# A change to a kernel

A Trainium2 kernel in raw Bass. Each change is traced through the code before it is run; then its result is given, and at the end why.

## The inputs

From the reference program:

~~~python
D_MODEL = 1024
BATCH = 1
SEQ = 128
DEPTH = 4
DEC_BATCH = 1
DEC_SEQ = 128
PAST_LEN = 128
GRID_W = 64
N_MIXERS = 3
N_A = (DEPTH + 2) // 3
N_B = (DEPTH + 1) // 3
N_C = DEPTH // 3
NORM_EPS = 1e-6
D_FF = 256 * ((8 * D_MODEL // 3 + 255) // 256)
FFN_CONV = 3
ML_D_IN = 2 * D_MODEL
ML_HEADS = 4
ML_DK = ML_D_IN // (2 * ML_HEADS)
ML_DV = ML_D_IN // ML_HEADS
ML_CONV = 3
ML_CHUNK = 128
HEAD_DIM = 64
SWA_HEADS = D_MODEL // HEAD_DIM
SWA_KV = SWA_HEADS // 4
SWA_WINDOW = 128
Q_BLOCK = 128
ROPE_BASE = 10000.0
NA_HEADS = D_MODEL // HEAD_DIM
NA_KH = 8
NA_KW = 16
NEG_INF = -1e30
kernel_name = 'hybrid_mlstm_swa_natten_diffusion_step'
~~~

The reference program's inputs, by name, type and shape:

~~~text
x_prompt: float32 [1, 128, 1024]
x_sample: float32 [1, 128, 1024]
state_mlstm_C: float32 [1, 2, 2, 4, 256, 512]
state_mlstm_n: float32 [1, 2, 2, 4, 256]
state_mlstm_m: float32 [1, 2, 2, 4]
cache_swa_k: float32 [1, 1, 4, 128, 64]
cache_swa_v: float32 [1, 1, 4, 128, 64]
cache_na_k: float32 [1, 1, 16, 128, 64]
cache_na_v: float32 [1, 1, 16, 128, 64]
c: float32 [1, 1024]
c_ctx: float32 [1024]
ada_w: float32 [4, 1024, 6144]
ada_b: float32 [4, 6144]
norm_w: float32 [4, 2, 1024]
final_norm_w: float32 [1024]
ffn_w_up: float32 [4, 1024, 5632]
ffn_conv_w: float32 [4, 3, 5632]
ffn_conv_b: float32 [4, 5632]
ffn_w_down: float32 [4, 2816, 1024]
ml_w_up: float32 [2, 1024, 4096]
ml_conv_w: float32 [2, 3, 2048]
ml_conv_b: float32 [2, 2048]
ml_w_qk: float32 [2, 2048, 2048]
ml_w_v: float32 [2, 2048, 2048]
ml_w_gate: float32 [2, 2048, 16]
ml_b_gate: float32 [2, 16]
ml_norm_w: float32 [2, 2048]
ml_skip: float32 [2, 2048]
ml_w_down: float32 [2, 2048, 1024]
swa_w_qkv: float32 [1, 1024, 1536]
swa_sink: float32 [1, 16]
swa_w_o: float32 [1, 1024, 1024]
na_w_qkv: float32 [1, 1024, 3072]
na_rpb: float32 [1, 16, 15, 31]
na_w_o: float32 [1, 1024, 1024]
~~~

## The kernel

This version passes the check below. Parts that the changes do not touch are left out, as marked.

~~~python
import numpy as np
import concourse.bass as bass
import concourse.mybir as mybir
F32 = mybir.dt.float32
F32R = mybir.dt.float32r
ALU = mybir.AluOpType
ACT = mybir.ActivationFunctionType
AX_X = mybir.AxisListType.X
P = 128
D = 1024
DEPTH = 4
T = 128
NS = 2
TOK = NS * T
KD = D // P
# ... lines 16 to 20 left out
MH = 4
DK = DIN // (2 * MH)
DV = DIN // MH
HD = 64
NH = D // HD
# ... lines 26 to 44 left out
COL = {}
# ... lines 46 to 120 left out
def unit(u, nk):
    if nk == KD and u < 4 * nk:
        half, rest = divmod(u, 2 * nk)
        pair, rest = divmod(rest, nk)
        return pair, half * nk // 2 + rest // 2, rest % 2
    pair, rest = divmod(u, 2 * nk)
# ... lines 127 to 129 left out
def units(w, t):
    out = []
    for u in range(16 * t, 16 * t + 16):
        pair, k, rest = unit(u, w.shape[0] // P)
# ... lines 134 to 136 left out
def host_tile(tile, w):
    kind, i = tile[0], tile[1]
    j = ML_INDEX.get(i, 0)
    if kind == "ada":
        p, k = divmod(tile[2], ADA_PHASE)
        rows = w["ada_w"][i][k * P:(k + 1) * P]
# ... lines 143 to 167 left out
HEAD_ORDER = [4 * g + p // 2 + 2 * (p % 2) for g in range(NH // 4) for p in range(4)]
# ... lines 169 to 176 left out
    def put(name, a, rows=P):
# ... lines 178 to 230 left out
def build(nc, io):
    base = (nc.sbuf_base + 63) // 64 * 64
    KB = 1024
    def sb(name, cols, dt, at, rows=P):
# ... lines 235 to 269 left out
    RB = sb("RB", 2 * TOK, F32, rW)
    RBW = sb("RBW", T, F32, rW + 2 * KB)
# ... lines 272 to 277 left out
    vrow = sb("vrow", NS * D, F32, rA + 16 * KB)
# ... lines 279 to 282 left out
    cache = sb("cache", 2 * D, F32, rB + 20 * KB)
    Ea = [sb("Ea0", 4 * T, F32, rA + 24 * KB), sb("Ea1", 4 * TOK, F32, rB + 28 * KB)]
    Sa = sb("Sa", 4 * TOK, F32, rX)
    PTa = [sb("PTa0", 4 * T, F32, rT + 8 * KB), sb("PTa1", 4 * TOK, F32, rX + 4 * KB)]
    O_hi = sb("O_hi", KD * TOK, F32R, rW)
    O_lo = sb("O_lo", KD * TOK, F32R, rA)
# ... lines 289 to 291 left out
    at = 192 * KB
    def small_sb(name, cols, dt=F32, rows=P):
        nonlocal at
        t = sb(name, cols, dt, at, rows)
# ... lines 296 to 317 left out
    last_e = small_sb("last_e", 2 * MH)
# ... lines 319 to 321 left out
    sums = small_sb("sums", 4)
# ... lines 323 to 326 left out
    ps = [nc.alloc_psum_tensor(f"ps{b}", [P, 512], F32) for b in range(8)]
    ACC, UP, ADA_PS, MISC = ps[0:4], ps[4:6], ps[6], ps[7]
    SCORES = (UP[1], MISC)
    def sc(name, k=0, n=1, rows=P, r0=0):
        return small[r0:r0 + rows, COL[name] + k:COL[name] + k + n]
    ident = small[:, COL["ident"]:COL["ident"] + P]
    def v3(ap, b):
        return ap.rearrange("p (a b) -> p a b", b=b)
    names = """raw0 raw1 raw2 raw3 hi_done lo_done half_used
# ... lines 336 to 346 left out
        s_mm nm_done exp_done esink_in esink_done rsum_done pn_done pt_mm pt_a pt_d o_mm o_hi o_lo
        yt_mm yrow_a yrow_d y_landed""".split()
    S = {n: nc.alloc_semaphore(n) for n in names}
# ... lines 350 to 363 left out
    def split_lo(dve, n):
# ... lines 365 to 367 left out
        for h in range(2):
            m = 2 * n + h
            dve.wait_ge(S["hi_done"], m + 1)
            dve.tensor_tensor(spl_lo[m % SPL][:, :], raw[r % RAW][:, h * HALF:(h + 1) * HALF],
                              spl_hi[m % SPL][:, :].bitcast(F32), ALU.subtract).then_inc(S["lo_done"], 1)
    def tile_used(eng, n):
        eng.wait_ge(S["half_used"], 2 * n + 2)
    def pair_used(eng, n0, nk, pair):
        eng.wait_ge(S["half_used"], 2 * n0 + -(-pair_end(pair, nk) // 8))
    def ends_pair(nk, t):
        return [p for p in range(4) if -(-pair_end(p, nk) // 16) == t + 1]
# ... lines 379 to 394 stand in the diff
        def __call__(self, ins):
            ins.then_inc(self.sem, 1)
            self.n += 1
        def wait(self):
            self.eng.wait_ge(self.sem, self.n)
    with nc.Block() as block:
        @block.sync
# ... lines 402 to 412 left out
        def _(pe):
            def weights_stationary(n, chunk, k0, bank, first, last, norm=None):
                for h in range(2):
                    m = 2 * n + h
                    pe.wait_ge(S["lo_done"], m + 1)
                    if norm is not None:
                        pe.wait_ge(S["h_done"], 4 * norm + 2 * h + 2)
                    for b in range(2):
                        for k in range(4):
                            c = slice(k * 256 + b * P, k * 256 + b * P + P)
# ... lines 423 to 427 left out
                            pe.matmul(out, w_hi, x_hi, start=st, stop=False, skip_group_check=True)
                            pe.matmul(out, w_hi, x_lo, start=False, stop=False, skip_group_check=True)
                            mm = pe.matmul(out, w_lo, x_hi, start=False, stop=en, skip_group_check=True)
                    mm.then_inc(S["half_used"], 1)
            def rows_stationary(n, chunk, first, last):
                for h in range(2):
                    m = 2 * n + h
                    pe.wait_ge(S["lo_done"], m + 1)
                    for s in range(NS):
                        a_hi, a_lo = chunk(h, s)
                        for a, parts in ((a_hi, (spl_hi, spl_lo)), (a_lo, (spl_hi,))):
                            for w in parts:
                                for c in range(2):
                                    st = first and h == 0 and a is a_hi and w is spl_hi
                                    en = last and h == 1 and a is a_lo
                                    mm = pe.matmul(ACC[2 * s + c][:, :], a, w[m % SPL][:, c * 512:(c + 1) * 512], start=st,
                                                   stop=en, skip_group_check=True)
                    mm.then_inc(S["half_used"], 1)
            def half_rows(tile, banks, h_base=None):
                t = tile[-1]
                for h in range(2):
                    m = 2 * INDEX[tile] + h
                    pe.wait_ge(S["lo_done"], m + 1)
                    if h_base is not None:
                        pe.wait_ge(S["h_done"], h_base + 2 * t + h + 1)
                    for k in range(2):
                        for s in range(NS):
                            a_hi, a_lo = both(H_hi, H_lo)(4 * t + 2 * h + k, s)
                            for a, w in ((a_hi, spl_hi), (a_hi, spl_lo), (a_lo, spl_hi)):
                                mm = pe.matmul(banks[s][:, :], a, w[m % SPL][:, k * 512:(k + 1) * 512],
                                               start=t == h == k == 0 and a is a_hi and w is spl_hi,
                                               stop=t == h == k == 1 and a is a_lo, skip_group_check=True)
                    mm.then_inc(S["half_used"], 1)
            def project(n0, t, nk, chunk, ready=None, halves=(0, 1)):
                for h in halves:
                    m = 2 * (n0 + t) + h
                    pe.wait_ge(S["lo_done"], m + 1)
                    if ready is not None:
                        ready(2 * t + h)
                    for c in range(8):
                        pair, k, o = unit(16 * t + 8 * h + c, nk)
                        w_hi, w_lo = (w[m % SPL][:, c * P:(c + 1) * P] for w in (spl_hi, spl_lo))
                        x_hi, x_lo = chunk(k)
                        out = ACC[pair][:, o * TOK:(o + 1) * TOK]
                        st, en = k == 0 and o == 0, k == nk - 1 and o == 1
                        pe.matmul(out, w_hi, x_hi, start=st, stop=False, skip_group_check=True)
                        pe.matmul(out, w_hi, x_lo, start=False, stop=False, skip_group_check=True)
                        mm = pe.matmul(out, w_lo, x_hi, start=False, stop=en, skip_group_check=True)
                    mm.then_inc(S["half_used"], 1)
            def ada(i, g):
# ... lines 478 to 482 left out
                for j in range(4):
                    mm = pe.matmul(ADA_PS[32 * j:32 * j + ADA_M, 0:ADA_N], cond_wide[:, k * ADA_M:(k + 1) * ADA_M],
                                   raw[r % RAW][:, j * ADA_N:(j + 1) * ADA_N], start=k == 0, stop=k == ADA_PHASE - 1,
                                   skip_group_check=True)
# ... lines 487 to 492 left out
            def mod_rows(i, phase):
                pe.wait_ge(S["modb_done"], 3 * i + phase + 1)
                for b in range(4):
                    mm = pe.transpose(ADA_PS[:, b * P:(b + 1) * P], mod_b[:, b * P:(b + 1) * P], ident)
                mm.then_inc(S["modT_mm"], 1)
            def col(t, k, s=None):
                o = k * TOK + (0 if s is None else s * T)
                return t[:, o:o + (TOK if s is None else T)]
            def both(hi, lo):
                return lambda k, s=None: (col(hi, k, s), col(lo, k, s))
            def squares(q, pair):
                pe.wait_ge(S["sq_done"], 4 * q + pair + 1)
                for c in range(2):
                    for s in range(NS):
                        mm = pe.matmul(MISC[:, s:s + 1], sq[pair % 2][:, c * TOK + s * T:c * TOK + (s + 1) * T], sc("ones"),
                                       start=pair == 0 and c == 0 and s == 0, stop=pair == 3 and c == 1,
                                       skip_group_check=True)
                mm.then_inc(S["ssq_mm"], 1)
            def norm(q):
# ... lines 512 to 517 left out
                pe.matmul(MISC[:, TOK:2 * TOK], sc("ones").to_broadcast([P, P]), diag[:, :], start=True, stop=True,
                          skip_group_check=True).then_inc(S["rbc_mm"], 1)
                fill(after)
            def mlstm(i):
                j = ML_INDEX[i]
                n0 = INDEX["ml_x", i, 0]
                for t in range(8):
                    pe.wait_ge(S["conv_done"], 8 * j + t + 1)
                    weights_stationary(n0 + t, both(H_hi, H_lo), 0, UP[t % 2], True, True,
# ... lines 527 to 530 left out
                for k in range(KI):
                    w_hi, w_lo = wg_hi[:, 16 * k:16 * k + 16], wg_lo[:, 16 * k:16 * k + 16]
                    a_hi, a_lo = both(A_hi, A_lo)(k)
                    pe.matmul(MISC[0:16, 0:TOK], w_hi, a_hi, start=k == 0, stop=False)
                    pe.matmul(MISC[0:16, 0:TOK], w_hi, a_lo, start=False, stop=False)
                    mm = pe.matmul(MISC[0:16, 0:TOK], w_lo, a_hi, start=False, stop=k == KI - 1)
                mm.then_inc(S["gates_mm"], 1)
                n0 = INDEX["ml_qk", i, 0, 0]
                for t in range(16):
                    if t % 2 == 0:
                        pe.wait_ge(S["qk_evac"], 8 * j + t // 2 + 1)
                    weights_stationary(n0 + t, both(B_hi, B_lo), 8 * (t % 2), UP[(t // 2) % 2], t % 2 == 0, t % 2 == 1)
# ... lines 543 to 545 left out
                for b in range(2):
                    for hs in range(4 * b, 4 * b + 4):
                        h, s = hs // 2, hs % 2
                        for c in range(2):
                            mm = pe.matmul(ACC[b][:, (hs % 4) * T:(hs % 4 + 1) * T], col(K, 2 * h + c, s),
                                           col(Q, 2 * h + c, s), start=hs % 4 == 0 and c == 0, stop=c == 1,
                                           skip_group_check=True)
                    mm.then_inc(S["st_mm"], 1)
                for b in range(2):
                    for c in range(4):
                        mm = pe.transpose(ACC[2 + b][:, c * P:(c + 1) * P], col(K, 4 * b + c, 0), ident)
                    mm.then_inc(S["st_mm"], 1)
                pe.wait_ge(S["row_dve"], ROW_DVE * j + ROW_C)
                for s in range(NS):
                    mm = pe.transpose(MISC[:, 36 * s:36 * s + 36], gc[0:36, s * T:(s + 1) * T], ident[0:36, 0:36])
# ... lines 561 to 581 left out
                def gate_z(t):
                    pe.wait_ge(S["z_silu"], 8 * j + t + 1)
                    weights_stationary(INDEX["ml_z", i, t], both(H_hi, H_lo), 0, UP[t % 2], True, True)
                for h in range(MH):
# ... lines 586 to 605 left out
                for t in range(8):
                    project(n0, t, KI, both(A_hi, A_lo), ready)
                    if t == 2:
                        pe.wait_ge(S["n_evac"], MH * (j + 1))
                    if t in (3, 5):
                        squares(2 * i + 1, (t - 3) // 2)
            def state_rows(j, h):
                q = 4 * j + h
                if h == 0:
                    pe.wait_ge(S["row_dve"], ROW_DVE * (j + 1))
                    pe.wait_ge(S["row_act"], ROW_ACT * (j + 1))
                else:
                    pe.wait_ge(S["den_done"], q)
# ... lines 619 to 625 stand in the diff
                                   ident[0:36, 32 * d + h:32 * d + h + 1].to_broadcast([36, P]), RBW[0:36, :],
                                   start=d == 0, stop=d == 1, skip_group_check=True)
                mm.then_inc(S["bc_mm"], 1)
            def denominators(j, h):
                q = 4 * j + h
                pe.wait_ge(S["em_done"], 2 * q + 2)
                pe.wait_ge(S["p_done"], q + 1)
                pe.wait_ge(S["qs_done"], q + 1)
                pe.matmul(UP[0][:, :], sc("ones").to_broadcast([P, P]), Pw[h % 2][:, :], start=True, stop=False,
                          skip_group_check=True)
                for d in range(2):
                    for c in range(2):
                        o = 16 * j + (4 * d + h) * 2 + c
                        mm = pe.matmul(UP[0][:, (2 * d + 1) * T:(2 * d + 2) * T],
                                       sc("n0", o).to_broadcast([P, P]), state_queries(h, d)[:, c, :],
                                       start=False, stop=d == 1 and c == 1, skip_group_check=True)
                mm.then_inc(S["den_mm"], 1)
            def values(i, j, h):
# ... lines 644 to 647 left out
                pe.matmul(ACC[1][:, :], PT[:, h * TOK + T:(h + 1) * TOK], v[:, DIN + h * DV:DIN + (h + 1) * DV],
                          start=True, stop=False, skip_group_check=True)
                pe.wait_ge(S["qs_lo_done"], q + 1)
                for d in range(2):
                    m = 2 * n + d
                    pe.wait_ge(S["lo_done"], m + 1)
                    for c in range(2):
                        o = slice((2 * c + d) * T, (2 * c + d + 1) * T)
                        for a, w in ((qs_hi, spl_hi), (qs_hi, spl_lo), (qs_lo, spl_hi)):
                            mm = pe.matmul(ACC[1][:, :], a[:, o], w[m % SPL][:, c * DV:(c + 1) * DV], start=False,
                                           stop=d == 1 and c == 1 and a is qs_lo, skip_group_check=True)
                    mm.then_inc(S["half_used"], 1)
            def state(j, h):
# ... lines 661 to 672 left out
                for d in range(2):
                    mm = pe.matmul(MISC[0:1, d * DK:(d + 1) * DK], last_e[:, 2 * h + d:2 * h + d + 1],
                                   knat[:, h * DK:(h + 1) * DK], start=d == 0, stop=d == 1, skip_group_check=True)
                mm.then_inc(S["n_mm"], 1)
            def head_rows(j, h):
# ... lines 678 to 680 left out
                for f in range(4):
                    for s in range(NS):
                        o = ((f % 2) * 2 + s) * T
                        mm = pe.transpose(ACC[2 + f // 2][:, o:o + T], hn[:, s * DV + f * P:s * DV + (f + 1) * P], ident)
                mm.then_inc(S["ht_mm"], 1)
            def attention(i):
                a = i - 1
                nb = 4 if a == 0 else 8
                A, B = (ACC[0], ACC[1]), (UP[1], MISC)
                o0 = INDEX["o", i, 0]
                def attended(k):
                    o = o_column(k)
                    return O_hi[:, o:o + TOK], O_lo[:, o:o + TOK]
                def queries(hh, banks, rows, roped=None):
                    pe.wait_ge(S["row_a"], rows)
                    pe.wait_ge(S["row_d"], rows)
                    if roped:
                        pe.wait_ge(S["roped"], roped)
                    for b in range(2):
                        for p in range(4):
                            pr, s = 4 * hh + 2 * b + p // 2, p % 2
                            mm = pe.transpose(banks[b][:, p * T:(p + 1) * T],
                                              qrow[:, s * D + pr * P:s * D + (pr + 1) * P], ident)
                        mm.then_inc(S["tq_mm"], 1)
                def keys(hh):
                    for b, bank in enumerate((ACC[2], ACC[3], UP[0])):
                        for p in range(4):
                            blk, src = divmod(12 * hh + 4 * b + p, 3)
                            rows = cache[:, blk * P:(blk + 1) * P] if src == 2 else \
                                krow[:, src * nb * P + blk * P:src * nb * P + (blk + 1) * P]
                            mm = pe.transpose(bank[:, p * T:(p + 1) * T], rows, ident)
                        mm.then_inc(S["tk_mm"], 1)
                def scores(u):
# ... lines 714 to 718 left out
                    for p in range(4):
                        hd = HEAD_ORDER[4 * g + p]
                        r0 = HD * (hd % 2)
                        blk = hd // 4 if a == 0 else hd // 2
                        q_ = qT[r0:r0 + HD, (hd // 2) * TOK + s * T:(hd // 2) * TOK + (s + 1) * T]
                        mm = pe.matmul(SCORES[p // 2][:, (p % 2) * width:(p % 2 + 1) * width], q_,
                                       kT[r0:r0 + HD, blk * 3 * T + s * T:blk * 3 * T + s * T + width],
                                       start=p % 2 == 0, stop=p % 2 == 1, skip_group_check=True)
                    mm.then_inc(S["s_mm"], 1)
                def weights(u):
# ... lines 729 to 735 left out
                    for b in range(1 + s):
                        for p in range(4):
                            o = (4 * b + p) * T
                            mm = pe.transpose(ACC[2 + b][:, p * T:(p + 1) * T], Ea[s][:, o:o + T], ident)
                    mm.then_inc(S["pt_mm"], 1)
                def values(u):
                    g, s = u // 2, u % 2
                    w = 8 * a + u
                    pe.wait_ge(S["pt_a"], w + 1)
# ... lines 745 to 764 stand in the diff
                        half_rows(("kv", i, t), A, 8 * i)
                    for t in range(2):
                        half_rows(("q", i, 0, t), B)
                    pe.wait_ge(S["roped"], 1)
                    pe.wait_ge(S["cache_landed"], 16)
                    keys(0)
# ... lines 771 to 817 left out
                else:
# ... lines 819 to 854 left out
                    pe.wait_ge(S["row_a"], 7)
                    pe.wait_ge(S["row_d"], 7)
                    half_rows(("qkv", i, 2, 1, 0), A)
                    pe.wait_ge(S["pt_a"], 8 * a + 4)
                    pe.wait_ge(S["pt_d"], 4 * a + 2)
                    queries(1, (ACC[2], ACC[3]), 7)
                    values(3)
# ... lines 862 to 868 stand in the diff
                    pe.wait_ge(S["tk_d"], 3)
                    scores(4)
                    pe.wait_ge(S["row_a"], 8)
                    pe.wait_ge(S["row_d"], 8)
                    output_half(0)
                    mod_rows(i, 1)
                    scores(5)
# ... lines 876 to 882 left out
                    scores(7)
                    fill(2)
                    weights(6)
                    values(5)
                    fill(2)
                    weights(7)
                    values(6)
# ... lines 890 to 896 stand in the diff
                        mod_rows(i, 2)
                    elif t == 2:
                        squares(2 * i + 1, 0)
                        squares(2 * i + 1, 1)
            def ffn(i):
                n0 = INDEX["ffn_up", i, 0]
                for j in range(NJ):
                    k = NJ * i + j
                    g_bank, v_bank = (ACC[2], ACC[3]) if j % 2 else (UP[0], UP[1])
# ... lines 906 to 937 left out
            for g in range(4):
                pe.wait_ge(S["hm_done"], 4 * 2 * DEPTH + g + 1)
                for s in range(NS):
                    for c in range(2):
                        k = 2 * g + c
                        mm = pe.transpose(ACC[g][:, s * TOK + c * P:s * TOK + (c + 1) * P],
                                          yT[:, k * TOK + s * T:k * TOK + (s + 1) * T], ident)
                mm.then_inc(S["yt_mm"], 1)
        @block.scalar
        def _(act):
            def copy(out, in_, sem, scale=1.0):
                act.activation(out, in_, ACT.Copy, scale=scale).then_inc(S[sem], 1)
            def square(q, pair):
                if q == 0:
                    act.wait_ge(S["x_loaded"], 16)
                else:
                    act.wait_ge(S["x_done"], 4 * q - 4 + pair + 1)
                if 4 * q + pair >= 2:
                    act.wait_ge(S["ssq_mm"], 4 * q + pair - 1)
                act.activation(sq[pair % 2][:, :], x[:, pair * 512:(pair + 1) * 512], ACT.Square
                               ).then_inc(S["sq_done"], 1)
            def norm(q):
                for g in range(4):
                    act.wait_ge(S["hf_done"], 4 * q + g + 1)
                    copy(H_hi[:, g * 512:(g + 1) * 512], hf[g % 2][:, :], "hhi_done")
            def project(n0, count, nk, q, begin=0):
                for t in range(begin, count):
                    split_hi(act, n0 + t + 1)
                    for pair in ends_pair(nk, t - 1):
                        square(q, pair)
# ... lines 968 to 973 left out
            def mlstm(i):
# ... lines 975 to 977 left out
                def silu_hi(t):
# ... lines 979 to 983 left out
                    copy(part(B_hi, t), ow[t % 2][:, :], "xc_hi")
                for t in range(8):
                    split_hi(act, n0 + t + 1)
                    tile_used(act, n0 + t)
                    copy(part(A_hi, t), UP[t % 2][:, :], "xm_hi")
                    for b in range(2):
                        w = COL["ml_conv_w"] + (3 * j + 1) * KI + 2 * t + b
                        c = COL["ml_conv_b"] + j * KI + 2 * t + b
                        act.activation(t1[t % 2][:, b * TOK:(b + 1) * TOK], UP[t % 2][:, b * TOK:(b + 1) * TOK],
# ... lines 993 to 998 left out
                copy(wg_hi[:, :], wg_raw[:, :], "wg_hi_done")
                n0 = INDEX["ml_qk", i, 0, 0]
                for g in range(4):
                    split_hi(act, n0 + 2 * g + 1)
                    if g == 0:
                        act.wait_ge(S["gates_mm"], j + 1)
                        act.activation(g16[0:16, :], MISC[0:16, 0:TOK], ACT.Identity,
                                       bias=sc("b_gate", j, rows=16)).then_inc(S["g16_done"], 1)
# ... lines 1007 to 1016 left out
                    if g == 3:
                        act.wait_ge(S["row_dve"], ROW_DVE * j + ROW_G)
                        act.activation(RBW[0:36, :], RB[0:36, T:TOK], ACT.Exp,
                                       bias=sc("m0", j, rows=36)).then_inc(S["row_act"], 1)
# ... lines 1021 to 1030 left out
                for d in range(2):
                    act.dma_start(io["new_m"][0, j, d:d + 1, :].rearrange("a h -> h a"),
                                  m_out[32 * d:32 * d + MH, :]).then_inc(S["m_landed"], 16)
                for half in range(2):
# ... lines 1035 to 1040 left out
                    for c in range(2):
                        copy(v[:, half * 1024 + c * 512:half * 1024 + (c + 1) * 512], ACC[c][:, :], "v_evac_a")
                def z_silu(t):
                    tile_used(act, INDEX["ml_z", i, t])
                    act.wait_ge(S["z_mul"], 8 * j + t + 1)
                    act.activation(t1[t % 2][:, :], UP[t % 2][:, :], ACT.Silu).then_inc(S["z_silu"], 1)
                def z_hi(t):
                    act.wait_ge(S["z_mul"], 2 + 8 * j + t + 1)
                    copy(part(A_hi, t), part(XCS, t), "z_hi")
                act.wait_ge(S["pt_done"], 4 * (j + 1))
                act.wait_ge(S["qs2_done"], 4 * (j + 1))
                for h in range(MH):
# ... lines 1053 to 1066 left out
            def exps(j, h):
# ... lines 1068 to 1075 left out
                for d in range(2):
                    act.activation(Em[h % 2][:, d * TOK:(d + 1) * TOK], UP[d][:, TOK:2 * TOK],
                                   ACT.Exp).then_inc(S["em_done"], 1)
                act.wait_ge(S["e_done"], 5 * q + 4)
                copy(last_e[:, 2 * h:2 * h + 2], E[h % 2][:, T - 1:TOK + 1:TOK - T + 1], "e_done")
            def head(i, j, h):
# ... lines 1082 to 1085 left out
                copy(qs_hi[:, :], Q[:, 2 * h * TOK:(2 * h + 2) * TOK], "qs_hi_done")
# ... lines 1087 to 1095 left out
                for e in range(4):
                    act.wait_ge(S["cn_mm"], 4 * q + e + 1)
                    copy(c_stage[:, e * DV:(e + 1) * DV], ACC[2 + e % 2][:, :], "cn_evac")
                act.wait_ge(S["cn_evac"], 4 * q + 4)
                for d in range(2):
                    act.dma_start(io["new_C"][0, j, d, h].rearrange("(c p) v -> p c v", p=P),
                                  v3(c_stage[:, d * HALF:(d + 1) * HALF], DV)).then_inc(S["c_landed"], 16)
# ... lines 1103 to 1105 left out
                copy(n_out[0:1, :], MISC[0:1, :], "n_evac")
# ... lines 1107 to 1109 left out
            def attention(i):
                a = i - 1
                nb = 4 if a == 0 else 8
                name = "swa" if a == 0 else "na"
                act.dma_start(cache[:, 0:2 * nb * P], io[name + "_cache"]).then_inc(S["cache_landed"], 16)
# ... lines 1115 to 1118 left out
                def rows(t, hh, bank):
                    copy(t[:, hh * 512:(hh + 1) * 512], bank[:, :], "row_a")
                def queries(hh, bank):
                    act.wait_ge(S["tq_mm"], 4 * a + 2 * hh + 1)
                    copy(qT[:, 2 * hh * 512:(2 * hh + 1) * 512], bank[:, :], "tq_a")
                def keys(hh):
                    for b, bank in ((0, ACC[2]), (2, UP[0])):
                        act.wait_ge(S["tk_mm"], 3 * (a + hh) + b + 1)
                        copy(kT[:, (3 * hh + b) * 512:(3 * hh + b + 1) * 512], bank[:, :], "tk_a")
# ... lines 1128 to 1130 left out
                def exps(u):
# ... lines 1132 to 1135 left out
                    for k in range(4):
                        if a == 1 and s == 1:
                            src, scale = Sa[:, k * width:(k + 1) * width], 1.0
                        else:
                            src, scale = SCORES[k // 2][:, (k % 2) * width:(k % 2 + 1) * width], HD ** -0.5
                        act.activation(Ea[s][:, k * width:(k + 1) * width], src, ACT.Exp, bias=nm[:, k:k + 1],
                                       scale=scale, accum_out=sums[:, k:k + 1]).then_inc(S["exp_done"], 1)
                    if a == 0:
                        act.wait_ge(S["esink_in"], w + 1)
                        act.activation(esink[:, :], esink[:, :], ACT.Exp).then_inc(S["esink_done"], 1)
                def weights(u):
                    w = 8 * a + u
                    act.wait_ge(S["pt_mm"], w + 1)
# ... lines 1149 to 1156 stand in the diff
                    used("kv", i, 1)
                    for s in range(NS):
                        act.wait_ge(S["row_k"], s + 1)
                        copy(vrow[:, s * 512:(s + 1) * 512].rearrange("p (h e d) -> p h e d", e=2, d=HD),
                             ACC[s][:, 256:512].rearrange("p (h e d) -> p h e d", e=1, d=HD)
                             .to_broadcast([P, KV, 2, HD]), "row_v")
                    split("q", i, 0, 1)
                    act.wait_ge(S["row_v"], 1)
                    for which, t in zip("kv", (krow, vrow)):
                        export(which, t[:, 0:512].rearrange("p (h e d) -> p h e d", e=2, d=HD)[:, :, 0, :])
                    split("q", i, 1, 0)
                    used("q", i, 0, 1)
                    rows(qrow, 0, UP[1])
# ... lines 1170 to 1175 left out
                    rows(qrow, 1, ACC[0])
# ... lines 1177 to 1189 left out
                else:
# ... lines 1191 to 1194 left out
                    rows(qrow, 0, ACC[0])
# ... lines 1196 to 1198 left out
                    rows(krow, 0, UP[1])
# ... lines 1200 to 1204 left out
                    rows(vrow, 0, ACC[0])
# ... lines 1206 to 1211 left out
                    rows(qrow, 1, ACC[0])
# ... lines 1213 to 1221 left out
                    rows(krow, 1, ACC[0])
# ... lines 1223 to 1229 left out
                    rows(vrow, 1, ACC[0])
# ... lines 1231 to 1233 left out
                    for which, t in zip("kv", (krow, vrow)):
                        export(which, t[:, 0:D].rearrange("p (h d) -> p h d", d=HD))
# ... lines 1236 to 1246 left out
            def ffn(i):
# ... lines 1248 to 1250 left out
                def taps(dst, bank, j, blk, sem):
                    for b in range(2):
                        k = blk + 2 * j + b
# ... lines 1254 to 1258 left out
                def gated_hi(j):
                    act.wait_ge(S["gt_done"], NJ * i + j + 1)
                    copy(G_hi[:, j * 512:(j + 1) * 512], gt[j % 2][:, :], "ghi_done")
                for j in range(NJ):
                    k = NJ * i + j
                    g_bank, v_bank = (ACC[2], ACC[3]) if j % 2 else (UP[0], UP[1])
# ... lines 1265 to 1288 left out
            for k, name in enumerate(("z_silu", "qk_evac")):
                act.activation(credit[0:1, 4 + k:5 + k], sc("ones", rows=1), ACT.Copy).then_inc(S[name], 2)
# ... lines 1291 to 1315 left out
        def _(dve):
# ... lines 1317 to 1342 left out
            def residual(r, pair):
# ... lines 1344 to 1349 left out
                dve.wait_ge(S["x_done"], 4 * r + pair + 1)
            def inverse_rms(q):
                dve.wait_ge(S["ssq_mm"], 4 * q + 4)
                dve.tensor_scalar(var[:, :], MISC[:, 0:NS], 1.0 / D, EPS, ALU.mult, ALU.add).then_inc(S["xvar_done"], 1)
                dve.wait_ge(S["rstd_done"], q + 1)
                dve.tensor_tensor(v3(diag[:, :], T), ident.unsqueeze(1).to_broadcast([P, NS, T]),
                                  rstd[:, :].unsqueeze(2).to_broadcast([P, NS, T]), ALU.mult).then_inc(S["diag_done"], 1)
# ... lines 1357 to 1362 left out
            def norm(q):
                inverse_rms(q)
                def h_lo(g):
                    dve.wait_ge(S["hhi_done"], 4 * q + g + 1)
                    dve.tensor_tensor(H_lo[:, g * 512:(g + 1) * 512], hf[g % 2][:, :],
                                      H_hi[:, g * 512:(g + 1) * 512].bitcast(F32), ALU.subtract).then_inc(S["h_done"], 1)
# ... lines 1369 to 1387 left out
            def side_taps(dst, bank, blk, before, after, half_sem, half_base, done_sem):
# ... lines 1389 to 1403 left out
            def mlstm(i):
# ... lines 1405 to 1407 left out
                def xc_lo(t):
                    dve.wait_ge(S["xc_hi"], 8 * j + t + 1)
                    dve.tensor_tensor(part(B_lo, t), ow[t % 2][:, :], part(B_hi, t).bitcast(F32),
                                      ALU.subtract).then_inc(S["xc_lo"], 1)
# ... lines 1412 to 1424 left out
                dve.tensor_tensor(wg_lo[:, :], wg_raw[:, :], wg_hi[:, :].bitcast(F32),
                                  ALU.subtract).then_inc(S["wg_done"], 1)
# ... lines 1427 to 1429 left out
                for g in range(4):
# ... lines 1431 to 1437 left out
                    if g == 2:
# ... lines 1439 to 1442 left out
                        def scan(dst, src, add, op, initial):
                            for r0, step in ((0, 1), (32, -1)):
                                for s in range(NS):
                                    o = slice(s * T, (s + 1) * T)
                                    rows = slice(r0, r0 + MH)
# ... lines 1448 to 1496 left out
                def z_lo(t):
                    dve.wait_ge(S["z_hi"], 8 * j + t + 1)
                    dve.tensor_tensor(part(A_lo, t), part(XCS, t), part(A_hi, t).bitcast(F32),
                                      ALU.subtract).then_inc(S["z_lo"], 1)
# ... lines 1501 to 1538 left out
            def reciprocals(j, h):
# ... lines 1540 to 1546 left out
                link(dve.tensor_tensor(own[:, :], UP[0][:, :], own[:, :], ALU.max))
                link.wait()
                dve.reciprocal(own[:, :], own[:, :]).then_inc(S["den_done"], 1)
            def scaled_queries(j, h):
                q = 4 * j + h
                dve.wait_ge(S["den_done"], q + 1)
                for d in range(2):
                    ins = dve.tensor_tensor(state_queries(h, d), state_queries(h, d),
                                            den[h % 2][:, d * TOK + T:(d + 1) * TOK].unsqueeze(1).to_broadcast([P, 2, T]),
                                            ALU.mult)
                ins.then_inc(S["qs2_done"], 1)
            def head(i, j, h):
# ... lines 1559 to 1561 left out
                dve.tensor_tensor(qs_lo[:, :], Q[:, 2 * h * TOK:(2 * h + 2) * TOK], qs_hi[:, :].bitcast(F32),
                                  ALU.subtract).then_inc(S["qs_lo_done"], 1)
# ... lines 1564 to 1573 left out
                for s in range(NS):
                    dve.tensor_scalar(hn[:, s * DV:(s + 1) * DV], ACC[s][:, :], mv[:, 2 * s:2 * s + 1],
                                      rstd[:, s:s + 1], ALU.subtract, ALU.mult).then_inc(S["hn_done"], 1)
            def head_columns(j, h):
                q = 4 * j + h
                dve.wait_ge(S["ht_mm"], q + 1)
                for f in range(4):
                    k = 4 * h + f
                    o = slice(k * TOK, (k + 1) * TOK)
# ... lines 1583 to 1585 left out
            def rope(t, c0, count):
# ... lines 1587 to 1592 left out
                for f in range(2):
                    for e in range(2):
                        link(dve.tensor_tensor(uv[:, :, f, e, :], xv[:, :, f, 1 - e, :],
                                               tab[:, f, e, :].unsqueeze(1).to_broadcast([P, heads, 16]), ALU.mult))
                link(dve.tensor_tensor(v3(rope_t[:, 0:w], HD), v3(t[:, c0:c0 + w], HD),
                                       sc("cos", 0, 64).unsqueeze(1).to_broadcast([P, heads, HD]), ALU.mult))
                link.wait()
                dve.tensor_tensor(t[:, c0:c0 + w], rope_t[:, 0:w], rope_u[:, 0:w], ALU.add).then_inc(S["roped"], 1)
            def attention(i):
# ... lines 1602 to 1606 left out
                def rows(t, hh, bank):
# ... lines 1608 to 1614 left out
                def maxima(u):
# ... lines 1616 to 1619 left out
                    if s == 0 or a == 0:
                        for b in range(2):
                            link(dve.tensor_reduce(mx[:, 2 * b:2 * b + 2], v3(SCORES[b][:, 0:2 * width], width),
                                                   AX_X, ALU.max))
                    else:
                        for b in range(2):
                            sa, sp_ = v3(Sa[:, b * 512:(b + 1) * 512], TOK), v3(SCORES[b][:, :], TOK)
                            hd = 4 * g + 2 * b
                            link(dve.scalar_tensor_tensor(sa[:, :, 0:T], sp_[:, :, 0:T], HD ** -0.5,
                                                          v3(bias[:, hd * T:(hd + 2) * T], T), ALU.mult, ALU.add))
                            link(dve.tensor_scalar(sa[:, :, T:TOK], sp_[:, :, T:TOK], HD ** -0.5, None, ALU.mult))
                        link.wait()
                        link(dve.tensor_reduce(mx[:, :], v3(Sa[:, :], TOK), AX_X, ALU.max))
                    link.wait()
                    if a == 0:
                        dve.scalar_tensor_tensor(nm[:, :], mx[:, :], -HD ** -0.5, nsink[:, 4 * g:4 * g + 4], ALU.mult,
                                                 ALU.min).then_inc(S["nm_done"], 1)
                        dve.wait_ge(S["nm_done"], w + 1)
                        dve.tensor_tensor(esink[:, :], nm[:, :], nsink[:, 4 * g:4 * g + 4],
                                          ALU.subtract).then_inc(S["esink_in"], 1)
                    else:
                        dve.tensor_scalar(nm[:, :], mx[:, :], -1.0 if s else -HD ** -0.5, None,
# ... lines 1642 to 1647 left out
                        link(dve.tensor_tensor(sums[:, :], sums[:, :], esink[:, :], ALU.add))
                        link.wait()
                    if w:
                        dve.wait_ge(S["pn_done"], w)
                    dve.reciprocal(rsum[:, :], sums[:, :]).then_inc(S["rsum_done"], 1)
                def weights(u):
                    dve.wait_ge(S["pt_mm"], 8 * a + u + 1)
# ... lines 1655 to 1664 stand in the diff
                    used("kv", i, 1)
                    for s in range(NS):
                        dve.tensor_copy(
                            krow[:, s * 512:(s + 1) * 512].rearrange("p (h e d) -> p h e d", e=2, d=HD),
                            ACC[s][:, 0:256].rearrange("p (h e d) -> p h e d", e=1, d=HD)
                            .to_broadcast([P, KV, 2, HD])).then_inc(S["row_k"], 1)
# ... lines 1671 to 1676 left out
                    rows(qrow, 0, MISC)
# ... lines 1678 to 1686 left out
                    rows(qrow, 1, ACC[1])
# ... lines 1688 to 1715 left out
                else:
# ... lines 1717 to 1719 left out
                    rows(qrow, 0, ACC[1])
                    split("qkv", i, 1, 0, 1)
                    dve.wait_ge(S["bias_landed"], 16)
                    link(dve.tensor_tensor(v3(bias[:, :], T), v3(bias[:, :], T),
                                           sc("na_mask", 0, T).unsqueeze(1).to_broadcast([P, NH, T]), ALU.add))
                    split("qkv", i, 2, 0, 0)
                    used("qkv", i, 1, 0, 1)
                    rows(krow, 0, MISC)
# ... lines 1728 to 1732 left out
                    rows(vrow, 0, ACC[1])
# ... lines 1734 to 1740 left out
                    rows(qrow, 1, ACC[1])
# ... lines 1742 to 1751 left out
                    rows(krow, 1, ACC[1])
# ... lines 1753 to 1759 left out
                    rows(vrow, 1, ACC[1])
# ... lines 1761 to 1780 left out
            def ffn(i):
                n0 = INDEX["ffn_up", i, 0]
                w0 = COL["ffn_conv_w"] + 3 * i * FB
                def gated_lo(j):
                    dve.wait_ge(S["ghi_done"], NJ * i + j + 1)
                    o = slice(j * 512, (j + 1) * 512)
                    dve.tensor_tensor(G_lo[:, o], gt[j % 2][:, :], G_hi[:, o].bitcast(F32),
                                      ALU.subtract).then_inc(S["glo_done"], 1)
# ... lines 1789 to 1830 left out
            for g in (1, 3):
                dve.wait_ge(S["yt_mm"], g + 1)
                dve.tensor_copy(y_columns(g), v3(ACC[g][:, :], TOK)).then_inc(S["yrow_d"], 1)
        @block.gpsimd
        def _(pool):
# ... lines 1836 to 1860 left out
            for i in range(DEPTH):
                norm(2 * i)
                if MIXER[i] == "mlstm":
# ... lines 1864 to 1871 left out
                    for h in range(MH):
# ... lines 1873 to 1877 left out
                        pool.tensor_tensor(v3(Pw[h % 2][:, :], TOK), v3(E[h % 2][:, :], TOK),
                                           weights.to_broadcast([P, 2, TOK]), ALU.mult).then_inc(S["p_done"], 1)
# ... lines 1880 to 1924 left out
~~~

## The check

Each version is built for the chip and then run in the instruction-level simulator with its race detector on. The run must end, and the outputs must be finite and agree with the reference within bounds. A version can fail by a data race, a semaphore race, a deadlock, NaN or inf, wrong values, a read of memory that it has not written, or a refusal by the build. The simulator fills memory that was never written with NaN and refuses most reads of bytes that still belong to an earlier tile.

## Change 1, to the kernel above

~~~diff
--- before.py
+++ after.py
@@ -379,16 +379,14 @@
     def o_column(k):
         g = k // 2
         return 512 * (2 * (g % 2) + g // 2) + TOK * (k % 2)
-    def out_half(t, g, s, e):
+    def out_pairs(t, g, s):
         o = o_column(2 * g)
-        return t[HD * e:HD * e + HD, o:o + 2 * TOK].rearrange("p (a s t) -> p a s t", s=2, t=T)[:, :, s, :]
+        return t[:, o:o + 2 * TOK].rearrange("p (a s t) -> p a s t", s=2, t=T)[:, :, s, :]
     def state_queries(h, d=None):
         t = Q[:, 2 * h * TOK:(2 * h + 2) * TOK].rearrange("p (c d t) -> p c d t", c=2, d=2)
         return t if d is None else t[:, :, d, :]
     def y_columns(g):
         return v3(yrow[:, :], D)[:, :, g * TOK:(g + 1) * TOK]
-    def psum_half(e):
-        return UP[0][HD * e:HD * e + HD, :].rearrange("p (a e t) -> p a e t", e=2, t=T)[:, :, e, :]
     class Link:
         def __init__(self, eng, name):
             self.eng, self.sem, self.n = eng, S[name], 0
@@ -619,7 +617,8 @@
                     pe.wait_ge(S["em_done"], 2 * q)
                     pe.wait_ge(S["qs_done"], q)
                 for d in range(2):
-                    pe.matmul(UP[d][:, :], ident[0:36, 32 * d + h:32 * d + h + 1].to_broadcast([36, P]), RB[0:36, :],
+                    r = slice(32 * d, 32 * d + MH)
+                    pe.matmul(UP[d][:, :], ident[r, 32 * d + h:32 * d + h + 1].to_broadcast([MH, P]), RB[r, :],
                               start=True, stop=True)
                 for d in range(2):
                     mm = pe.matmul(MISC[:, d * T:(d + 1) * T],
@@ -745,20 +744,21 @@
                     if s:
                         pe.wait_ge(S["pt_d"], w // 2 + 1)
                     if w:
-                        pe.wait_ge(S["o_lo"], 2 * w)
-                    for p in range(4):
-                        hd = HEAD_ORDER[4 * g + p]
-                        k = hd % 4
-                        blk = hd // 4 if a == 0 else hd // 2
-                        for e in range(1 + s):
-                            o = (p * (1 + s) + e) * T
-                            vals = cache[:, (nb + blk) * P:(nb + blk + 1) * P] if e else \
-                                vrow[:, s * nb * P + blk * P:s * nb * P + (blk + 1) * P]
-                            mm = pe.matmul(UP[0][:, k * T:(k + 1) * T], vals, PTa[s][:, o:o + T],
-                                           start=p == 0 and e == 0, stop=e == s, skip_group_check=True)
+                        pe.wait_ge(S["o_lo"], w)
+                    for pair in range(2):
+                        for src in range(1 + s):
+                            for e in range(2):
+                                hd = 4 * g + 2 * pair + e
+                                blk = hd // 4 if a == 0 else hd // 2
+                                o = ((2 * e + pair) * (1 + s) + src) * T
+                                c = blk * P + HD * e
+                                vals = cache[:, nb * P + c:nb * P + c + HD] if src else \
+                                    vrow[:, s * nb * P + c:s * nb * P + c + HD]
+                                mm = pe.matmul(UP[0][HD * e:HD * e + HD, pair * T:(pair + 1) * T], vals, PTa[s][:, o:o + T],
+                                               start=pair == 0 and src == 0, stop=src == s, skip_group_check=True)
                     mm.then_inc(S["o_mm"], 1)
                 def output_half(h):
-                    pe.wait_ge(S["o_lo"], 16 * a + 8)
+                    pe.wait_ge(S["o_lo"], 8 * a + 4)
                     project(o0, 0, KD, attended, halves=(h,))
                 if a == 0:
                     for t in range(2):
@@ -862,7 +862,7 @@
                     half_rows(("qkv", i, 2, 1, 1), A)
                     pe.wait_ge(S["tq_a"], 4)
                     pe.wait_ge(S["tq_d"], 4)
-                    pe.wait_ge(S["o_lo"], 16 * a + 8)
+                    pe.wait_ge(S["o_lo"], 8 * a + 4)
                     keys(1)
                     fill(1)
                     pe.wait_ge(S["tk_a"], 6)
@@ -890,7 +890,7 @@
                     fill(1)
                     values(7)
                     fill(1)
-                pe.wait_ge(S["o_lo"], 16 * (a + 1))
+                pe.wait_ge(S["o_lo"], 8 * (a + 1))
                 for t in range(1, 4):
                     project(o0, t, KD, attended)
                     if t == 1:
@@ -1149,8 +1149,7 @@
                     copy(PTa[u % 2][:, 0:512], ACC[2][:, :], "pt_a")
                 def attended(u):
                     act.wait_ge(S["o_mm"], 8 * a + u + 1)
-                    for e in range(2):
-                        copy(out_half(O_hi, u // 2, u % 2, e), psum_half(e), "o_hi")
+                    copy(out_pairs(O_hi, u // 2, u % 2), v3(UP[0][:, 0:TOK], T), "o_hi")
                 if a == 0:
                     split("kv", i, 1)
                     split("q", i, 0, 0)
@@ -1655,10 +1654,9 @@
                     dve.tensor_copy(PTa[1][:, 512:1024], ACC[3][:, :]).then_inc(S["pt_d"], 1)
                 def attended(u):
                     g, s = u // 2, u % 2
-                    dve.wait_ge(S["o_hi"], 2 * (8 * a + u) + 2)
-                    for e in range(2):
-                        dve.tensor_tensor(out_half(O_lo, g, s, e), psum_half(e), out_half(O_hi, g, s, e).bitcast(F32),
-                                          ALU.subtract).then_inc(S["o_lo"], 1)
+                    dve.wait_ge(S["o_hi"], 8 * a + u + 1)
+                    dve.tensor_tensor(out_pairs(O_lo, g, s), v3(UP[0][:, 0:TOK], T), out_pairs(O_hi, g, s).bitcast(F32),
+                                      ALU.subtract).then_inc(S["o_lo"], 1)
                 if a == 0:
                     split("kv", i, 1)
                     split("q", i, 0, 0)
~~~

### Trace

1. The hunks in order.
 - Helpers: `out_half(t, g, s, e)` becomes `out_pairs(t, g, s)` over all partitions; `psum_half` goes. They address O_hi, O_lo and UP[0].
 - `state_rows`: the matmuls into UP[0] and UP[1] contract over 4 partitions (`r`) of ident and RB instead of 36.
 - PE `values`: new loops pair/src/e, 64-column stationary operands, output at `UP[0][HD*e:HD*e+HD, pair*T:...]`; the `o_lo` wait goes from 2w to w.
 - `output_half`, the wait before `keys(1)`, and the wait before the projection: `o_lo` 16a+8, 16a+8, 16(a+1) become 8a+4, 8a+4, 8(a+1).
 - ACT `attended`: one copy per u, `o_hi` +1 instead of +2.
 - DVE `attended`: one subtraction per u, `o_lo` +1 instead of +2, `o_hi` wait 8a+u+1.

2. `out_pairs` shapes. `o_column(2g)` = 512*(2*(g%2)+g//2): 0, 1024, 512, 1536 for g=0..3. The slice of 2*TOK=512 columns is viewed as (a=2, s=2, t=128), and `[:, :, s, :]` gives [128, 2, 128]. The source `v3(UP[0][:, 0:TOK], T)` is [128, 2, 128]. For a=1 the columns are o+256+128s, which is `o_column(2g+1)`+128s, so a is the head pair within the group. The largest end is 1536+512=2048 = KD*TOK, within the tensor.

3. `state_rows`, numbers. d=0: r=0:4, stationary column h, rows 0..3, with a single 1 at row h. d=1: r=32:36, column 32+h, with a 1 at row 32+h. `.to_broadcast([MH, P])` is [4,128], RB[r,:] is [4,512], output [128,512]. Each output row is therefore RB[32d+h], which the 36-row product also selected. The bytes read are a subset of those formerly read, so `row_dve`/`row_act`, waited on earlier in this function at h=0, cover them no less.

4. Is a contraction starting at partition 32 legal, and do two row tiles collide? The Trainium skill's TensorE page places operands at 0/32/64/96, and both operands start at the same partition. The PSUM page forbids different row tiles writing one bank at once. Here d=0 goes to UP[0] and d=1 to UP[1], and the next pair goes to MISC, so neighbouring row tiles never share a bank. `denominators` returns to UP[0] only after `em_done` 2q+2 and `p_done` and `qs_done`; `em_done` follows ACT's reads of UP[d], which follow these products. Both products have `start=True, stop=True` over the whole bank, so no old bit matters. The increment `bc_mm` sits on the later MISC matmul, and matmuls finish in program order.

5. `values`, head mapping. HEAD_ORDER for one group, p=0..3, is offsets 0, 2, 1, 3. The new code takes offset 2*pair+e at slot p=2e+pair: (pair,e)=(0,0) gives p=0, offset 0; (0,1) gives p=2, offset 1; (1,0) gives p=1, offset 2; (1,1) gives p=3, offset 3. All agree. The column `o=((2e+pair)(1+s)+src)*T` is the old `(p(1+s)+e)*T` with src in the old e's role. Last trip at s=1: (3*2+1)*128=896, end 1024 = 4*TOK, the size of PTa1. At s=0 the last is 384..512, the size of PTa0.

6. Value columns. At a=0, nb=4, blk=hd//4 and each block holds one KV head twice (`e=2` in the `vrow` write), so c=128*blk+64*e is KV head hd//4. At a=1, blk=hd//2 and c selects head hd itself. The old code multiplied the full 128 columns and then kept output rows 64e..64e+63, the same stationary columns. Largest at a=1, s=1: nb*P+7*128+64+64=2048 = NS*D in vrow, and for src=1 the same end in cache (2*D). Every byte lies inside the block the former operand read under the same waits.

7. Output placement. vals is [128,64], PTa is [128,128], output [64,128] at partitions 0 or 64. The TensorE page ties the column tile to the output's start partition, and 64 is allowed. All four operands are declared F32. Column pair*T with rows 64e is then read as `a`=pair, rows 64e of O_hi, matching step 2. The whole of UP[0][:, 0:256] is written: two pairs times two halves of 64 rows.

8. Does the second `start=True` wipe the first half's partial sum? Order for s=1: (pair 0, src 0, e 0, start), (0,0,1, start), (0,1,0), (0,1,1), then pair 1 with no start. By the PSUM page, a start clears the bank's bits only in the 32-partition quadrants written. e=0 writes quadrants 0 and 1, e=1 quadrants 2 and 3, so e=1's start leaves e=0's bits set and src=1 accumulates. Pair 1 finds columns 128..255 with bits clear after those starts: src=0 overwrites and sets, src=1 adds. For s=0 there is only src=0 and each region is written once. Sums are complete, with stop on src==s.

9. Can the two column tiles collide in UP[0]? They use the same rows of the array and different column tiles, and the PSUM page allows different column tiles into one bank on disjoint partitions. The increment `o_mm` is on the last matmul (pair 1, src s, e 1); the TensorE page states that starts and ends are in program order, so the e=0 half is finished too.

10. Semaphore counts. Let w=8a+u. ACT waits `o_mm` ≥ w+1, then raises `o_hi` to w+1. DVE waits `o_hi` ≥ w+1, subtracts, raises `o_lo` to w+1. PE's `values` at w waits `o_lo` ≥ w. First: w=0 skips. w=1 needs 1, DVE's first. Middle: w=8 (a=1, u=0) needs 8, the total of a=0. Last: w=15 needs 15. Since DVE follows ACT's read and PE follows DVE's, UP[0] is not overwritten under either reader, and no PSUM collision remains.

11. Half-way waits. `output_half` at 8a+4 means u=0..3, groups 0 and 1. For t=0, `unit(u, 8)` with u=0..15 has half 0, rest%8//2 = k in 0..3, which are those groups' columns. `keys(1)` writes UP[0] after `o_lo` ≥ 8a+4, and the preceding PE instruction on that bank is values(3), whose result is read at count 12. The projection for t≥1 needs k up to 7, and waits 8(a+1), eight increments per layer. No printed wait retains a doubled count. The left-out attention lines cannot be checked for another `o_hi` or `o_lo` wait.

12. Operands of the merged instructions. The ACT copy reads F32 PSUM and writes F32R SBUF from partition 0. The DVE subtraction takes one PSUM input (UP[0]) and one SBUF input, O_hi bitcast to F32, so the one-PSUM-input rule holds. ACT's copy is ordered before it by `o_hi`, not by queue position. Both former 64-row halves are now covered by one 128-partition access over the same bytes.

13. Weighing. The riskiest access is the pair of half-bank accumulations into UP[0], with two starts in one bank; `out` at `HD * e:HD * e + HD` keeps them in separate quadrants, and `start=pair == 0 and src == 0` opens each once. The counts all halve consistently, and the 4-row products select the same rows. Nothing printed breaks; the residual risk is an unseen wait or a builder limit. The forecast is a pass.

Verdict before the run: it passes the check (chance of passing: 91 in 100).

### Result

The version passed the check. It also gave the right result on a Trainium2 chip.

## Why change 1 passed

A near version failed with a data race:

~~~text
PsumBankConflict: PSUM bank conflict (core 0): PE WRITE(ps7) and the earlier PE WRITE(ps7) both use PSUM bank 7, partitions 0-31, and nothing orders them: the earlier instruction is PE instruction #1298 and engine PE is only synchronized with PE instructions through #1295. PSUM collision: two Tensor Engine matmuls from different row tiles (stationary operands at SBUF partitions 0 and 32, tiling mode 32x128) write the same PSUM bank quadrant (partitions 0-127 and 0-127) without ordering. The PE array runs different row tiles of one tiling mode concurrently; on trn2 this is NRT error 1004 (PSUM_COLLISION) at 4 or more fp32 columns per matmul and silently wrong sums at 1-2 columns.
[cut]
~~~

From that version to this one:

~~~diff
--- before.py
+++ after.py
@@ -617,10 +617,12 @@
                     pe.wait_ge(S["em_done"], 2 * q)
                     pe.wait_ge(S["qs_done"], q)
-                for rows in (RB, RBW):
-                    for d in range(2):
-                        r = slice(32 * d, 32 * d + MH)
-                        out = UP[d][:, :] if rows is RB else MISC[:, d * T:(d + 1) * T]
-                        mm = pe.matmul(out, ident[r, 32 * d + h:32 * d + h + 1].to_broadcast([MH, P]), rows[r, :],
-                                       start=rows is RB or d == 0, stop=rows is RB or d == 1, skip_group_check=True)
+                for d in range(2):
+                    r = slice(32 * d, 32 * d + MH)
+                    pe.matmul(UP[d][:, :], ident[r, 32 * d + h:32 * d + h + 1].to_broadcast([MH, P]), RB[r, :],
+                              start=True, stop=True)
+                for d in range(2):
+                    mm = pe.matmul(MISC[:, d * T:(d + 1) * T],
+                                   ident[0:36, 32 * d + h:32 * d + h + 1].to_broadcast([36, P]), RBW[0:36, :],
+                                   start=d == 0, stop=d == 1, skip_group_check=True)
                 mm.then_inc(S["bc_mm"], 1)
             def denominators(j, h):
~~~

The place that could most easily have broken is `state_rows`. Its stationary operands `ident[r, ...]` now start at partition 0 for d=0 and 32 for d=1, so the two products are different row tiles.

The PSUM page decides the case: different row tiles may not write one bank at the same time, and software must keep them apart. Queue order on TensorE is not enough. Here each goes to its own bank, `UP[d]`. The following RBW products do share MISC, but keep `ident[0:36, ...]` and `RBW[0:36, :]`, so both start at partition 0 and are not different row tiles.

The near version sliced RBW by `r` too, and sent both products to `MISC[:, d * T:(d + 1) * T]`. The message reports two PE writes to ps7, which is MISC, from stationary partitions 0 and 32 in mode 32x128, with nothing ordering them. Disjoint columns did not help, since the rule is by bank and quadrant. It names no source lines, but those two matmuls fit it.

In `values`, the two halves contract over all 128 partitions and differ only in column tile, which the page allows in one bank on disjoint partitions. Each `start` clears bits only in its own two quadrants.

The trace in hindsight. The forecast was right. Step 4 decided it by applying the row-tile rule to UP[0] and UP[1]. It left one link out: the two MISC products share a bank, and what keeps them safe is their common start at partition 0 in `ident[0:36, ...]`.

Step 12 is false in "over the same bytes". In UP[0], `psum_half(1)` read columns 128..255 and 384..511 of partitions 64..127; the new read takes columns 0..255.

Step 4's claim about ACT's reads of UP[d] rests partly on left-out lines of `exps`. Step 11 left open unseen `o_hi` and `o_lo` waits; the pass shows that none of them breaks the simulated run, and the chip run gave the right result.

To carry over. When a matmul's contraction is cut to a few partitions, list the start partition of every stationary operand and the bank it writes: products of one tiling mode starting at 0 and 32 need separate banks or quadrants, or a wait or an explicit drain between them, while column tiles with the same rows may share a bank on disjoint partitions.
